# A change to a kernel

A Trainium2 kernel in Tile. Each change is traced through the code before it is run; then its result is given, and at the end why.

## The inputs

From the reference program:

~~~python
D_MODEL = 1024
BATCH = 1
SEQ = 512
DEPTH = 2
N_MIXERS = 4
N_META = 16
Q_BLOCK = 128
EPS = 1e-6
POOL_WINDOWS = (2, 4, 8, 16)
N_POOL_GROUPS = len(POOL_WINDOWS)
POOL_GROUP = D_MODEL // N_POOL_GROUPS
N_HEADS = 16
HEAD_DIM = D_MODEL // N_HEADS
MLA_HEADS = 16
MLA_Q_RANK = 384
MLA_KV_RANK = 256
MLA_NOPE = 64
MLA_ROPE = 32
MLA_V = 64
ROPE_THETA = 10000.0
D_FF = ((-(-8 * D_MODEL // 3) + 255) // 256) * 256
kernel_name = "hybrid_pool_sb_mla_fox_trunk"
_drawn_inputs = setup_inputs
def setup_inputs(seed: int = 0) -> dict:
    key = jax.random.key(seed)
    ks = jax.random.split(key, 24)
    f32 = jnp.float32
    def w(k, shape, fan_in):
        return jax.random.normal(k, shape, f32) * (fan_in ** -0.5)
    def gain(k, shape):
        return 1.0 + 0.02 * jax.random.normal(k, shape, f32)
    nA, nB, nC, nD = (_n_layers_of(m) for m in range(N_MIXERS))
    D = D_MODEL
    return {
        "x": jax.random.normal(ks[0], (BATCH, SEQ, D), f32),
        "meta": jax.random.normal(ks[1], (N_META, D), f32),
        "norm_mix": gain(ks[2], (DEPTH, D)),
        "norm_ffn": gain(ks[3], (DEPTH, D)),
        "pool_w": w(ks[4], (nA, N_POOL_GROUPS, POOL_GROUP, POOL_GROUP), POOL_GROUP),
        "pool_scale": gain(ks[5], (nA, D)),
        "sb_w_qkv": w(ks[6], (nB, D, 3 * N_HEADS * HEAD_DIM), D),
        "sb_w_o": w(ks[7], (nB, N_HEADS * HEAD_DIM, D), N_HEADS * HEAD_DIM),
        "mla_w_down": w(ks[8], (nC, D, MLA_Q_RANK + MLA_KV_RANK + MLA_ROPE), D),
        "mla_q_norm": gain(ks[9], (nC, MLA_Q_RANK)),
        "mla_kv_norm": gain(ks[10], (nC, MLA_KV_RANK)),
        "mla_w_uq": w(ks[11], (nC, MLA_Q_RANK, MLA_HEADS * (MLA_NOPE + MLA_ROPE)), MLA_Q_RANK),
        "mla_w_ukv": w(ks[12], (nC, MLA_KV_RANK, MLA_HEADS * (MLA_NOPE + MLA_V)), MLA_KV_RANK),
        "mla_w_o": w(ks[13], (nC, MLA_HEADS * MLA_V, D), MLA_HEADS * MLA_V),
        "fox_w_qkvf": w(ks[14], (nD, D, 3 * N_HEADS * HEAD_DIM + N_HEADS), D),
        "fox_b_f": 2.0 + 0.5 * jax.random.normal(ks[15], (nD, N_HEADS), f32),
        "fox_w_o": w(ks[16], (nD, N_HEADS * HEAD_DIM, D), N_HEADS * HEAD_DIM),
        "ffn_w_gate": w(ks[17], (DEPTH, D, D_FF), D),
        "ffn_w_up": w(ks[18], (DEPTH, D, D_FF), D),
        "ffn_w_down": w(ks[19], (DEPTH, D_FF, D), D_FF),
        "final_norm": gain(ks[20], (D,)),
    }
def setup_inputs(seed=0):
    import zlib
    import numpy as np
    out = dict(_drawn_inputs(seed))
    spreads = {}
    factors = {'norm_mix': 2.948, 'norm_ffn': 3.562, 'pool_scale': 3.461, 'final_norm': 2.946}
    for name, (base, spread) in spreads.items():
        noise = np.random.default_rng([zlib.crc32(name.encode()), seed]).standard_normal(out[name].shape)
        drawn = base * np.exp(spread * noise) if base else spread * noise
        out[name] = __import__('jax').numpy.asarray(drawn.astype(out[name].dtype))
    for name, factor in factors.items():
        out[name] = (out[name] * factor).astype(out[name].dtype)
    return out
~~~

## The kernel

This version passes the check below.

~~~python
from contextlib import ExitStack
import concourse.bass as bass
import concourse.tile as tile
from concourse import mybir
from concourse._compat import with_exitstack
F32 = mybir.dt.float32
F32R = mybir.dt.float32r
BF16 = mybir.dt.bfloat16
AF = mybir.ActivationFunctionType
ALU = mybir.AluOpType
P = 128
D = 1024
KC = D // P
SEQ = 512
META = 16
L = SEQ + META
HALF = L // 2
NH = 16
HD = 64
FF = 2816
NF = FF // P
EPS = 1e-6
WINDOWS = (2, 4, 8, 16)
BAND = 272
BOFF = 16
ROUNDS = ((0, 4), (4, 8), (8, 12), (12, 16), (16, 20), (20, 22))
NA = 1
BLK_OFF = (0, 144, 416, 832)
STRIP = 1360
LAST = (143, 415, 831, 1359)
def f32(ap):
    return ap.bitcast(F32)
@with_exitstack
def trunk(ctx: ExitStack, tc: tile.TileContext, x, meta, norm_mix, norm_ffn, pool_w, pool_scale, w_qkv, w_o,
          w_gate, w_up, w_down, final_norm, c_ident, c_band, c_mband, c_mask, out):
    nc = tc.nc
    const = ctx.enter_context(tc.tile_pool(name="const", bufs=1))
    main = ctx.enter_context(tc.tile_pool(name="main", bufs=1))
    small = ctx.enter_context(tc.tile_pool(name="small", bufs=2))
    psum = ctx.enter_context(tc.tile_pool(name="psum", bufs=1, space=bass.MemoryType.PSUM))
    turn = [0]
    NBLK = 29
    def blk(name, dt=F32, n=L):
        return main.tile([P, n], dt, tag="blk", name=name, bufs=NBLK)
    def ps(name, kind=None):
        if kind is None:
            kind = ("a" * NA + "b" * (4 - NA))[turn[0] % 4]
            turn[0] += 1
        return psum.tile([P, 2, 512], F32, tag="ps" + kind, name=name, bufs={"a": NA, "b": 4 - NA}[kind])
    def h2(t):
        return t.rearrange("p (a b) -> p a b", a=2)
    def wraw(src, name, eng=None):
        n, m = src.shape[1], src.shape[2]
        raw = main.tile([P, n * m], F32, tag="wraw", name=name, bufs=3)
        v = raw.rearrange("p (a b) -> p a b", a=n)
        (eng or nc.sync).dma_start(out=v, in_=src)
        return v
    def wsplit(v, name):
        n, m = v.shape[1], v.shape[2]
        hi = main.tile([P, n * m], F32R, tag="whi", name=name + "h", bufs=4)
        lo = main.tile([P, n * m], F32R, tag="wlo", name=name + "l", bufs=4)
        hv = hi.rearrange("p (a b) -> p a b", a=n)
        lv = lo.rearrange("p (a b) -> p a b", a=n)
        nc.scalar.copy(hv, v)
        nc.vector.tensor_tensor(out=lv, in0=v, in1=f32(hv), op=ALU.subtract)
        return hv, lv
    class Cols:
        def __init__(self, src, name, n=2):
            self.src, self.name, self.n, self.c = src, name, n, -1
        def unit(self, c):
            if c // self.n != self.c:
                self.c = c // self.n
                w = self.n * P
                self.raw = wraw(self.src[:, self.c * w:(self.c + 1) * w].rearrange("(k p) f -> p k f", p=P),
                                f"{self.name}r{self.c}")
            o = (c % self.n) * P
            return wsplit(self.raw[:, :, o:o + P], f"{self.name}{c}")
    def mm3(outs, wh, wl, xh, xl, start, stop, more=False):
        for i, (w, xx) in enumerate(((wh, xh), (wh, xl), (wl, xh))):
            for o, sl in outs:
                nc.tensor.matmul(o, lhsT=w, rhs=xx[:, sl], start=start and i == 0, stop=stop and i == 2,
                                 skip_group_check=more)
    AB = (slice(0, HALF), slice(HALF, L))
    TOK = slice(META, L)
    def ab(pt):
        return [(pt[:, 0, :HALF], AB[0]), (pt[:, 1, :HALF], AB[1])]
    ident = const.tile([P, P], F32, name="ident")
    identb = const.tile([P, P], BF16, name="identb")
    ones = const.tile([P, P], F32, name="ones")
    maskb = const.tile([P, 144], BF16, name="maskb")
    epst = const.tile([P, 1], F32, name="epst")
    gains = const.tile([P, 48], F32, name="gains")
    nc.vector.memset(ones, 1.0)
    nc.vector.memset(epst, EPS)
    hT = [blk(f"h{c}") for c in range(KC)]
    def rstd_of(ss, n, name, scale=1.0 / D):
        v = small.tile([P, 8], F32, tag="rsv", name=name + "v")[:, :n]
        r = small.tile([P, 8], F32, tag="rsr", name=name + "r")[:, :n]
        t = small.tile([P, 8], F32, tag="rst", name=name + "t")[:, :n]
        nc.vector.tensor_scalar(v, ss, scale, EPS, op0=ALU.mult, op1=ALU.add)
        nc.scalar.activation(t, v, AF.Sqrt)
        nc.vector.reciprocal(r, t)
        nc.vector.tensor_tensor(out=t, in0=r, in1=r, op=ALU.mult)
        nc.vector.tensor_tensor(out=t, in0=t, in1=v, op=ALU.mult)
        nc.vector.tensor_scalar(t, t, -0.5, 1.5, op0=ALU.mult, op1=ALU.add)
        nc.vector.tensor_tensor(out=r, in0=r, in1=t, op=ALU.mult)
        return r
    STARTS = (0, 128, 256, 384, 400)
    def norm_parts(gcol, name):
        uh, ul = [], []
        for c in range(KC):
            a, b = blk(f"{name}uh{c}", F32R), blk(f"{name}ul{c}", F32R)
            g = gains[:, gcol + c:gcol + c + 1]
            nc.scalar.activation(a, hT[c], AF.Copy, scale=g)
            nc.vector.scalar_tensor_tensor(b, hT[c], g, f32(a), op0=ALU.mult, op1=ALU.subtract)
            uh.append(a)
            ul.append(b)
        acc = blk(name + "acc")
        for c in range(KC):
            if c == 0:
                nc.scalar.activation(acc, hT[c], AF.Square)
            else:
                sq = blk(f"{name}sq{c}")
                nc.scalar.activation(sq, hT[c], AF.Square)
                nc.vector.tensor_tensor(out=acc, in0=acc, in1=sq, op=ALU.add)
        return uh, ul, acc
    def norm_bcast(acc, name, kind):
        pb = ps(name + "pb", kind)
        pss = pb[:, 1, 64:72]
        for j, s in enumerate(STARTS):
            nc.tensor.matmul(pss[:, j:j + 1], lhsT=acc[:, s:s + P], rhs=ones[:, 0:1], start=True, stop=True)
        ss = small.tile([P, 8], F32, tag="rss", name=name + "ss")[:, :5]
        nc.vector.tensor_copy(ss, pss[:, 0:5])
        r = rstd_of(ss, 5, name)
        for j, s in enumerate(STARTS):
            dg = small.tile([P, P], F32, tag="dg", name=name + "dg")
            nc.vector.tensor_scalar(dg, ident, r[:, j:j + 1], None, op0=ALU.mult)
            lo = s if j < 4 else 512
            n = P if j < 4 else META
            o = pb[:, 0, lo:lo + n] if j < 4 else pb[:, 1, 0:n]
            nc.tensor.matmul(o, lhsT=ones, rhs=dg[:, lo - s:lo - s + n], start=True, stop=True)
        rb = blk(name + "rb")
        nc.vector.tensor_copy(rb[:, 0:512], pb[:, 0, :])
        nc.vector.tensor_copy(rb[:, 512:L], pb[:, 1, 0:META])
        return rb
    with tc.tile_pool(name="start", bufs=1) as sp:
        nc.scalar.activation(sp.tile([P, 1], F32, name="warm"), epst, AF.Sqrt)
        xt = [sp.tile([P, D], F32, name=f"x{i}") for i in range(4)]
        mt = sp.tile([META, D], F32, name="mt")
        band_raw = sp.tile([P, 4 * BAND], F32, name="bandr")
        mband = sp.tile([META, 4, 32], F32, name="mband")
        grow = sp.tile([48, P], F32, name="grow")
        mask_raw = sp.tile([P, 144], F32, name="maskr")
        pwr = main.tile([P, 2, 4, 256], F32, tag="wraw", name="pwr", bufs=3)
        for i in range(4):
            nc.sync.dma_start(out=xt[i], in_=x[0, i * P:(i + 1) * P, :])
            if i == 0:
                nc.scalar.dma_start(out=mt, in_=meta)
                nc.scalar.dma_start(out=ident, in_=c_ident)
        nc.sync.dma_start(out=band_raw, in_=c_band)
        for i, (r0, src) in enumerate(((0, norm_mix), (16, norm_ffn), (32, pool_scale))):
            nc.scalar.dma_start(out=grow[r0:r0 + src.shape[0] * KC], in_=src.rearrange("l (c p) -> (l c) p", p=P))
        nc.scalar.dma_start(out=grow[40:48], in_=final_norm.rearrange("(c p) -> c p", p=P))
        nc.scalar.dma_start(out=mband, in_=c_mband)
        nc.scalar.dma_start(out=mask_raw, in_=c_mask)
        for k in range(2):
            nc.sync.dma_start(out=pwr[:, k], in_=pool_w[0, :, k * P:(k + 1) * P, :].rearrange("g p d -> p g d"))
        band = sp.tile([P, 4 * BAND], F32R, name="band")
        ahs, als = [], []
        def token_norm(t, n, name, on_act):
            ss = sp.tile([P, 1], F32, name=name + "s")
            sq = sp.tile([P, D], F32, name="sqj", bufs=2)
            if on_act:
                nc.scalar.activation(sq[:n], t, AF.Square, accum_out=ss[:n])
            else:
                nc.vector.scalar_tensor_tensor(sq[:n], t, 1.0, t, op0=ALU.mult, op1=ALU.mult, accum_out=ss[:n])
            v = sp.tile([P, 1], F32, name=name + "v")
            r = sp.tile([P, 1], F32, name=name + "r")
            q = sp.tile([P, 1], F32, name=name + "q")
            nc.vector.tensor_scalar(v[:n], ss[:n], 1.0 / D, EPS, op0=ALU.mult, op1=ALU.add)
            nc.scalar.activation(q[:n], v[:n], AF.Sqrt)
            nc.vector.reciprocal(r[:n], q[:n])
            nc.vector.tensor_scalar(q[:n], r[:n], r[:n], v[:n], op0=ALU.mult, op1=ALU.mult)
            nc.vector.tensor_scalar(q[:n], q[:n], -0.5, 1.5, op0=ALU.mult, op1=ALU.add)
            nc.vector.tensor_tensor(out=r[:n], in0=r[:n], in1=q[:n], op=ALU.mult)
            return r
        for i in range(4):
            r = token_norm(xt[i], P, f"tn{i}", i % 2 == 0)
            ah = sp.tile([P, D], F32R, name=f"ah{i}")
            al = sp.tile([P, D], F32R, name=f"al{i}")
            nc.scalar.activation(ah, xt[i], AF.Copy, scale=r)
            nc.vector.scalar_tensor_tensor(al, xt[i], r, f32(ah), op0=ALU.mult, op1=ALU.subtract)
            ahs.append(ah)
            als.append(al)
            if i == 0:
                r = token_norm(mt, META, "tnm", True)
                am = sp.tile([META, D], F32, name="am")
                nc.vector.tensor_scalar(am, mt, r[:META], None, op0=ALU.mult)
        nc.vector.tensor_copy(band, band_raw)
        pg = ps("pgain")
        nc.tensor.transpose(pg[:, 0, 0:48], grow, ident[0:48, 0:48])
        nc.vector.tensor_copy(gains, pg[:, 0, 0:48])
        ph, pl = [], []
        for c in range(KC):
            g = c // 2
            cs = slice(c * P, (c + 1) * P)
            pp = ps(f"pool{c}")
            def bsl(off, n):
                o = g * BAND + BOFF + off
                return band[:, o:o + n]
            def mm2(o, i, off, n, start, stop):
                nc.tensor.matmul(o, lhsT=ahs[i][:, cs], rhs=bsl(off, n), start=start, stop=False)
                nc.tensor.matmul(o, lhsT=als[i][:, cs], rhs=bsl(off, n), start=False, stop=stop)
            mm2(pp[:, 0, 0:HALF], 0, -META, HALF, True, False)
            nc.tensor.matmul(pp[:, 0, 0:32], lhsT=am[:, cs], rhs=mband[:, g, :], start=False, stop=False)
            mm2(pp[:, 0, 144:HALF], 1, 0, 120, False, True)
            mm2(pp[:, 1, 0:HALF], 2, HALF - 272, HALF, True, False)
            mm2(pp[:, 1, 0:24], 1, 120, 24, False, False)
            mm2(pp[:, 1, 136:HALF], 3, 0, 128, False, True)
            a, b = blk(f"ph{c}", F32R), blk(f"pl{c}", F32R)
            gc = gains[:, c:c + 1]
            nc.scalar.activation(h2(a), pp[:, :, :HALF], AF.Copy, scale=gc)
            nc.vector.scalar_tensor_tensor(h2(b), pp[:, :, :HALF], gc, f32(h2(a)), op0=ALU.mult, op1=ALU.subtract)
            ph.append(a)
            pl.append(b)
            if c < 2:
                if c == 0:
                    pws = []
                pws.append(wsplit(pwr[:, c], f"pw{c}"))
        nc.vector.tensor_copy(identb, ident)
        nc.vector.tensor_copy(maskb, mask_raw)
        for c in range(KC):
            g, d = c // 2, c % 2
            cs = slice(c * P, (c + 1) * P)
            pt = ps(f"xT{c}")
            nc.tensor.transpose(pt[:, 0, 0:META], mt[:, cs], ident[0:META, 0:META])
            for i in range(3):
                nc.tensor.transpose(pt[:, 0, META + i * P:META + (i + 1) * P], xt[i][:, cs], ident)
            nc.tensor.transpose(pt[:, 1, 0:P], xt[3][:, cs], ident)
            pm = ps(f"mix{c}")
            for k in range(2):
                ds = slice(d * P, (d + 1) * P)
                mm3(ab(pm), pws[k][0][:, g, ds], pws[k][1][:, g, ds], ph[2 * g + k], pl[2 * g + k], k == 0, k == 1)
            nc.scalar.copy(hT[c][:, 0:400], pt[:, 0, 0:400])
            nc.scalar.copy(hT[c][:, 400:L], pt[:, 1, 0:P])
            nc.vector.scalar_tensor_tensor(h2(hT[c]), pm[:, :, :HALF], gains[:, 32 + c:33 + c], h2(hT[c]),
                                           op0=ALU.mult, op1=ALU.add)
    def ffn(layer, gcol, after=None):
        full = layer == 0
        t0 = 0 if full else META
        n = (L - t0) // 2
        nt = 2 * n
        tok = slice(t0, L)
        halves = (slice(t0, t0 + n), slice(t0 + n, L))
        sh = (lambda t: t.rearrange("p (a b) -> p a b", a=2))
        rows = {"gate": w_gate[layer], "up": w_up[layer], "down": w_down[layer]}
        raws = {}
        def raw_gu(kind, f):
            if f % 2 == 0:
                raws[kind] = wraw(rows[kind][:, f * P:(f + 2) * P].rearrange("(k p) f -> p k f", p=P),
                                  f"r{kind}{layer}_{f}")
            return raws[kind][:, :, (f % 2) * P:(f % 2 + 1) * P]
        def down(r, c, hid):
            f0, f1 = ROUNDS[r]
            nf = f1 - f0
            if c % 4 == 0:
                raws["down"] = wraw(rows["down"][f0 * P:f1 * P, c * P:(c + 4) * P].rearrange("(k p) f -> p k f", p=P),
                                    f"rd{layer}_{r}_{c}")
            dh, dl = wsplit(raws["down"][:, :, (c % 4) * P:(c % 4 + 1) * P], f"wd{layer}_{r}_{c}")
            if full:
                pd = ps(f"pd{r}_{c}")
                o = [(pd[:, i, :n], slice(i * n, (i + 1) * n)) for i in range(2)]
                dv, hv = pd[:, :, :n], sh(hT[c])
            else:
                if c % 2 == 0:
                    raws["pd"] = ps(f"pd{r}_{c}")
                dv, hv = raws["pd"][:, c % 2, :], hT[c][:, tok]
                o = [(dv, slice(0, nt))]
            for j in range(nf):
                mm3(o, dh[:, j, :], dl[:, j, :], hid[j][0], hid[j][1], j == 0, j == nf - 1)
            nc.vector.tensor_tensor(out=hv, in0=dv, in1=hv, op=ALU.add)
        with tc.tile_pool(name=f"ffn{layer}", bufs=1) as fp:
            def wk(name):
                return fp.tile([P, HALF], F32, tag="wk", name=name, bufs=8)[:, :n]
            def split_hid(f, hd):
                hh, hl = blk(f"hh{f}", F32R)[:, :nt], blk(f"hl{f}", F32R)[:, :nt]
                nc.scalar.copy(hh, hd)
                nc.vector.tensor_tensor(out=hl, in0=hd, in1=f32(hh), op=ALU.subtract)
                return hh, hl
            def plain(f):
                parts = [wsplit(raw_gu(kind, f), f"w{kind}{f}") for kind in ("gate", "up")]
                if full:
                    pts = [ps(f"pg{f}", "b"), ps(f"pu{f}", "b")]
                    outs = [[(t[:, i, :n], halves[i]) for i in range(2)] for t in pts]
                    vals = [t[:, :, :n] for t in pts]
                    v = sh
                else:
                    t = ps(f"pgu{f}", "b")
                    outs = [[(t[:, i, :], tok)] for i in range(2)]
                    vals = [t[:, i, :] for i in range(2)]
                    v = lambda t: t
                for o, (wh, wl) in zip(outs, parts):
                    for k in range(KC):
                        mm3(o, wh[:, k, :], wl[:, k, :], uh[k], ul[k], k == 0, k == KC - 1)
                if f == 0:
                    fst.append(norm_bcast(acc, f"fb{layer}", "a"))
                rb = fst[0]
                g, sg, u = blk(f"g{f}")[:, :nt], blk(f"sg{f}")[:, :nt], blk(f"u{f}")[:, :nt]
                nc.vector.tensor_tensor(out=v(g), in0=vals[0], in1=v(rb[:, tok]), op=ALU.mult)
                nc.scalar.activation(sg, g, AF.Sigmoid)
                nc.vector.tensor_tensor(out=v(u), in0=vals[1], in1=v(rb[:, tok]), op=ALU.mult)
                nc.vector.tensor_tensor(out=g, in0=g, in1=sg, op=ALU.mult)
                nc.vector.tensor_tensor(out=u, in0=g, in1=u, op=ALU.mult)
                return split_hid(f, u)
            xh = [fp.tile([P, 4, HALF], F32R, name=f"xh{i}")[:, :, :n] for i in range(7)]
            xl = [fp.tile([P, 4, HALF], F32R, name=f"xl{i}")[:, :, :n] for i in range(7)]
            def operands():
                rb = fst[0]
                for m in range(4):
                    xn = []
                    for c in (m, m + 4):
                        t = blk(f"xn{c}")
                        nc.vector.scalar_tensor_tensor(t[:, tok], hT[c][:, tok], gains[:, gcol + c:gcol + c + 1],
                                                       rb[:, tok], op0=ALU.mult, op1=ALU.mult)
                        xn.append(t)
                    b11, b12, b21, b22 = [t[:, s] for t in xn for s in halves]
                    t1, t2, t3, t4 = [wk(f"t{i}") for i in range(4)]
                    for o, a, b in ((t1, b12, b11), (t2, b22, t1), (t3, b22, b12), (t4, b21, t2)):
                        nc.vector.tensor_tensor(out=o, in0=a, in1=b, op=ALU.subtract)
                    for i, o in enumerate((b11, t2, t1, b21, t3, b22, t4)):
                        nc.scalar.copy(xh[i][:, m, :], o)
                        nc.vector.tensor_tensor(out=xl[i][:, m, :], in0=o, in1=f32(xh[i][:, m, :]), op=ALU.subtract)
            def strassen(f):
                g, u = raw_gu("gate", f), raw_gu("up", f)
                a11, a12, a21, a22 = g[:, 0:4], g[:, 4:8], u[:, 0:4], u[:, 4:8]
                s21 = fp.tile([P, 8, P], F32, tag="sums", name="s21", bufs=3)
                s34 = fp.tile([P, 8, P], F32, tag="sums", name="s34", bufs=3)
                s2, s1, s3, s4 = s21[:, 0:4], s21[:, 4:8], s34[:, 0:4], s34[:, 4:8]
                for o, a, b, op in ((s1, a21, a22, ALU.add), (s2, s1, a11, ALU.subtract), (s3, a11, a21, ALU.subtract),
                                    (s4, a12, s2, ALU.subtract)):
                    nc.gpsimd.tensor_tensor(out=o, in0=a, in1=b, op=op)
                w = []
                for i, src in enumerate((g, s21, s34, a22)):
                    wh, wl = wsplit(src, f"ws{f}_{i}")
                    w += [(wh[:, j:j + 4], wl[:, j:j + 4]) for j in range(0, src.shape[1], 4)]
                wa11, wa12, ws2, ws1, ws3, ws4, wa22 = w
                pab, pc = ps(f"pab{f}"), ps(f"pc{f}")
                pa, pb, pc = pab[:, 0, :n], pab[:, 1, :n], pc[:, 0, :n]
                def prod(o, w, i, start):
                    for k in range(4):
                        mm3([(o, slice(0, n))], w[0][:, k, :], w[1][:, k, :], xh[i][:, k, :], xl[i][:, k, :],
                            start and k == 0, k == 3, not start)
                def keep(o, name):
                    t = wk(name)
                    nc.scalar.copy(t, o)
                    return t
                prod(pa, wa11, 0, True)
                m1 = keep(pa, "m1")
                prod(pb, ws2, 1, True)
                m6 = keep(pb, "m6")
                prod(pc, ws1, 2, True)
                m5 = keep(pc, "m5")
                prod(pa, wa12, 3, False)
                prod(pb, ws3, 4, False)
                m67 = keep(pb, "m67")
                prod(pc, ws4, 5, False)
                prod(pb, wa22, 6, False)
                g, sg, u = blk(f"g{f}")[:, :nt], blk(f"sg{f}")[:, :nt], blk(f"u{f}")[:, :nt]
                a, b = slice(0, n), slice(n, nt)
                tt = nc.vector.tensor_tensor
                nc.scalar.activation(sg[:, a], pa, AF.Sigmoid)
                tt(out=g[:, a], in0=pa, in1=sg[:, a], op=ALU.mult)
                tt(out=m6, in0=m6, in1=m1, op=ALU.add)
                tt(out=g[:, b], in0=pc, in1=m6, op=ALU.add)
                nc.scalar.activation(sg[:, b], g[:, b], AF.Sigmoid)
                tt(out=u[:, a], in0=pb, in1=m1, op=ALU.add)
                tt(out=m67, in0=m67, in1=m1, op=ALU.add)
                tt(out=u[:, b], in0=m67, in1=m5, op=ALU.add)
                tt(out=g[:, b], in0=g[:, b], in1=sg[:, b], op=ALU.mult)
                tt(out=u, in0=g, in1=u, op=ALU.mult)
                return split_hid(f, u)
            uh, ul, acc = norm_parts(gcol, f"f{layer}")
            fst = []
            prev = None
            for r, (f0, f1) in enumerate(ROUNDS):
                hid = []
                for f in range(f0, f1):
                    hid.append(plain(f) if f < 2 else strassen(f))
                    if f == 1:
                        operands()
                    if prev is not None:
                        per = KC // (f1 - f0)
                        for c in range((f - f0) * per, (f - f0 + 1) * per):
                            down(r - 1, c, prev)
                prev = hid
        done = after() if after is not None else lambda c: None
        for c in range(KC):
            down(len(ROUNDS) - 1, c, prev)
            done(c)
    ffn(0, 16)
    with tc.tile_pool(name="att", bufs=1) as ap:
        uh, ul, acc = norm_parts(8, "an")
        estrip = ap.tile([P, STRIP], BF16, name="estrip")
        nc.gpsimd.memset(estrip, 0.0)
        for c in LAST:
            nc.gpsimd.memset(estrip[:, c:c + 1], 1.0)
        cq, ck, cv = (Cols(w_qkv[0, :, i * D:(i + 1) * D], n, 1) for i, n in enumerate(("wq", "wk", "wv")))
        rbs = []
        def proj(p):
            res = []
            for i, cw in enumerate((cq, ck, cv)):
                wh, wl = cw.unit(p)
                pp = ps(f"pj{p}_{i}", "a")
                for k in range(KC):
                    mm3(ab(pp), wh[:, k, :], wl[:, k, :], uh[k], ul[k], k == 0, k == KC - 1)
                if not rbs:
                    rb = norm_bcast(acc, "ab", "b")
                    r8 = blk("r8")
                    nc.vector.tensor_scalar(r8, rb, HD ** -0.5, None, op0=ALU.mult)
                    rbs.extend((r8, rb, rb))
                f = blk(f"qf{p}_{i}")
                nc.vector.tensor_tensor(out=h2(f), in0=pp[:, :, :HALF], in1=h2(rbs[i]), op=ALU.mult)
                if i < 2:
                    a, b = (ap.tile([P, L], F32R, tag="qk", name=f"qk{p}_{i}{n}", bufs=6) for n in "hl")
                    nc.scalar.copy(a, f)
                    nc.vector.tensor_tensor(out=b, in0=f, in1=f32(a), op=ALU.subtract)
                    res.append((a, b))
                else:
                    pv = ps(f"pv{p}", "b")
                    for t in range(4):
                        nc.tensor.transpose(pv[:, 0, t * P:(t + 1) * P], f[:, META + t * P:META + (t + 1) * P], ident)
                    nc.tensor.transpose(pv[0:META, 1, 0:P], f[:, 0:META], ident)
                    vv = ap.tile([P, 5, 2, 2, HD], F32R, tag="vv", name=f"vv{p}", bufs=2)
                    for n, sl, src in ((P, slice(0, 4), pv[:, 0, :].rearrange("p (t h d) -> p t h d", t=4, h=2)),
                                       (META, slice(4, 5), pv[0:META, 1, 0:P].rearrange("p (t h d) -> p t h d", t=1, h=2))):
                        nc.scalar.copy(vv[:n, sl, :, 0, :], src)
                        nc.vector.tensor_tensor(out=vv[:n, sl, :, 1, :], in0=src, in1=f32(vv[:n, sl, :, 0, :]),
                                                op=ALU.subtract)
                    res.append(vv)
            return res
        def scores(p, hd, q, k):
            hs = slice(hd * HD, (hd + 1) * HD)
            sg = ap.tile([P, STRIP], F32, tag="sg", name=f"sg{p}{hd}", bufs=2)
            kp = ap.tile([P, STRIP], F32, tag="kp", name=f"kp{p}{hd}", bufs=2)
            t1, t2 = ps(f"z1{p}{hd}", "b"), ps(f"z2{p}{hd}", "b")
            regions = ([(0, t1[:, 0, 0:144], 0, 144), (1, t1[:, 0, 144:416], 0, 272), (2, t1[:, 1, 0:416], 0, 416)],
                       [(3, t2[:, 0, 0:HALF], 0, HALF), (3, t2[:, 1, 0:HALF], HALF, L)])
            diag = {0: t1[:, 0, 16:144], 1: t1[:, 0, 288:416], 2: t1[:, 1, 272:416], 3: t2[:, 1, 136:264]}
            for tz, regs in zip((t1, t2), regions):
                for i, o, k0, k1 in regs:
                    qs = slice(META + i * P, META + (i + 1) * P)
                    last = k1 >= META + (i + 1) * P
                    for j, (a, b) in enumerate(((0, 0), (0, 1), (1, 0))):
                        nc.tensor.matmul(o, lhsT=q[a][hs, qs], rhs=k[b][hs, k0:k1], start=j == 0,
                                         stop=j == 2 and not last)
                    if last:
                        dgo = diag[i]
                        nc.tensor.matmul(dgo, lhsT=identb, rhs=maskb[:, 0:dgo.shape[1]], start=False, stop=True)
                n = 416 if tz is t1 else HALF
                o = 0 if tz is t1 else 832
                src = tz[:, :, 0:n]
                for dst, s in ((kp, -1.0), (sg, 1.0)):
                    nc.scalar.activation(dst[:, o:o + 2 * n].rearrange("p (a b) -> p a b", a=2), src, AF.Sigmoid, scale=s)
            nc.vector.tensor_tensor_scan(kp[:, ::-1], kp[:, ::-1], estrip[:, ::-1], 1.0, op0=ALU.mult, op1=ALU.max)
            nc.vector.tensor_tensor(out=sg[:, 0:STRIP - 1], in0=sg[:, 0:STRIP - 1], in1=kp[:, 1:STRIP], op=ALU.mult)
            return sg
        def attend(p, hd, sg, vv, of):
            def tr(o, i, t, n=P):
                c0 = BLK_OFF[i] + (0 if t == 0 else META + (t - 1) * P)
                nc.tensor.transpose(o, sg[:, c0:c0 + n], ident)
            p1, p2 = ps(f"t1{p}{hd}", "b"), ps(f"t2{p}{hd}", "b")
            for i in range(4):
                tr(p1[:, 0, i * P:(i + 1) * P], i, 1)
            for i in range(1, 4):
                tr(p1[:, 1, (i - 1) * P:i * P], i, 2)
            tr(p1[:, 1, 384:512], 3, 4)
            for i in range(2, 4):
                tr(p2[:, 0, (i - 2) * P:(i - 1) * P], i, 3)
            for i in range(4):
                tr(p2[0:META, 1, i * P:(i + 1) * P], i, 0, META)
            a1 = [ap.tile([P, 2, 512], F32R, tag="a1", name=f"a1{p}{hd}{n}", bufs=3) for n in "hl"]
            a2 = [ap.tile([P, 256], F32R, tag="a2", name=f"a2{p}{hd}{n}", bufs=2) for n in "hl"]
            a0 = [ap.tile([META, 512], F32R, tag="a0", name=f"a0{p}{hd}{n}", bufs=2) for n in "hl"]
            for (a, b), src in ((a1, p1), (a2, p2[:, 0, 0:256]), (a0, p2[0:META, 1, :])):
                nc.scalar.copy(a, src)
                nc.vector.tensor_tensor(out=b, in0=src, in1=f32(a), op=ALU.subtract)
            po = ps(f"po{p}{hd}", "b")
            parts = ((0, [x_[:, 0, :] for x_ in a1], 0), (1, [x_[:, 1, 0:384] for x_ in a1], 1),
                     (2, a2, 2), (3, [x_[:, 1, 384:512] for x_ in a1], 3))
            lw = vv[0:META, 4, hd].rearrange("p a d -> p (a d)")
            for j in range(2):
                nc.tensor.matmul(po[:, 0, :], lhsT=lw, rhs=a0[j], start=j == 0, stop=False)
            for t, aa, i0 in parts:
                lw = vv[:, t, hd].rearrange("p a d -> p (a d)")
                for j in range(2):
                    nc.tensor.matmul(po[:, 0, i0 * P:512], lhsT=lw, rhs=aa[j], start=False, stop=t == 3 and j == 1)
            sh = ap.tile([HD, SEQ], F32, tag="sh", name=f"sh{p}{hd}", bufs=1)
            nc.scalar.copy(sh, po[HD:P, 0, :])
            nc.vector.tensor_tensor(out=of[hd * HD:(hd + 1) * HD], in0=po[0:HD, 0, :], in1=sh, op=ALU.add)
        osp = {}
        def finish(p, of):
            a, b = (ap.tile([P, SEQ], F32R, tag="os", name=f"os{p}{n}", bufs=10) for n in "hl")
            nc.scalar.copy(a, of)
            nc.vector.tensor_tensor(out=b, in0=of, in1=f32(a), op=ALU.subtract)
            osp[p] = (a, b)
        def wo(p0, p1):
            n = p1 - p0
            cw = Cols(w_o[0][p0 * P:p1 * P, :], f"wo{p0}")
            for c in range(KC):
                wh, wl = cw.unit(c)
                if c % 2 == 0:
                    pw = ps(f"pw{p0}_{c}", "a")
                for j in range(n):
                    mm3([(pw[:, c % 2, :], slice(0, SEQ))], wh[:, j, :], wl[:, j, :], *osp[p0 + j], j == 0, j == n - 1)
                nc.vector.tensor_tensor(out=hT[c][:, TOK], in0=pw[:, c % 2, :], in1=hT[c][:, TOK], op=ALU.add)
        cur = proj(0)
        for p in range(NH // 2):
            (q, k, vv) = cur
            of = ap.tile([P, SEQ], F32, tag="of", name=f"of{p}", bufs=1)
            s0 = scores(p, 0, q, k)
            s1 = scores(p, 1, q, k)
            attend(p, 0, s0, vv, of)
            attend(p, 1, s1, vv, of)
            finish(p, of)
            if p + 1 < NH // 2:
                cur = proj(p + 1)
            if p == 2:
                wo(0, 3)
        wo(3, 6)
        wo(6, 8)
    box = {}
    def final():
        fin = ctx.enter_context(tc.tile_pool(name="fin", bufs=1))
        ot = box["ot"] = fin.tile([P, 4, D], F32, name="ot")
        def chunk(c):
            hv = hT[c][:, TOK]
            hg = blk(f"hg{c}")[:, :SEQ]
            sq = blk(f"fsq{c}")[:, :SEQ]
            nc.scalar.activation(hg, hv, AF.Copy, scale=gains[:, 40 + c:41 + c])
            nc.scalar.activation(sq, hv, AF.Square)
            if c:
                nc.vector.tensor_tensor(out=box["acc"], in0=box["acc"], in1=sq, op=ALU.add)
            else:
                box["acc"] = sq
            pt = ps(f"fo{c}")
            for i in range(4):
                nc.tensor.transpose(pt[:, 0, i * P:(i + 1) * P], hg[:, i * P:(i + 1) * P], ident)
            nc.scalar.copy(ot[:, :, c * P:(c + 1) * P], pt[:, 0, :].rearrange("p (t d) -> p t d", t=4))
        return chunk
    ffn(1, 24, final)
    ot, acc = box["ot"], box["acc"]
    pss = ps("fss")
    for i in range(4):
        nc.tensor.matmul(pss[:, 0, i:i + 1], lhsT=acc[:, i * P:(i + 1) * P], rhs=ones[:, 0:1], start=True, stop=True)
    r = rstd_of(pss[:, 0, 0:4], 4, "fin")
    for i in range(4):
        if i % 2 == 0:
            nc.vector.tensor_scalar(ot[:, i, :], ot[:, i, :], r[:, i:i + 1], None, op0=ALU.mult)
        else:
            nc.scalar.activation(ot[:, i, :], ot[:, i, :], AF.Copy, scale=r[:, i:i + 1])
        (nc.sync if i % 2 == 0 else nc.scalar).dma_start(out=out[0, i * P:(i + 1) * P, :], in_=ot[:, i, :])
def _consts(np):
    ident = np.eye(P, dtype=np.float32)
    p = np.arange(P)[:, None]
    band = np.zeros((P, len(WINDOWS), BAND), np.float32)
    d = np.arange(BAND)[None, :] - BOFF - p
    mband = np.zeros((META, len(WINDOWS), 32), np.float32)
    t = np.arange(32)[None, :]
    s = np.arange(META)[:, None]
    for g, w in enumerate(WINDOWS):
        band[:, g] = ((d >= 0) & (d < w)) * np.float32(1.0 / w) - (d == 0)
        cnt = np.minimum(t + 1, w).astype(np.float32)
        mband[:, g] = ((t >= s) & (t - s < w)) / cnt - (t == s)
    mask = np.where(np.arange(144)[None, :] >= p, np.float32(-1e30), np.float32(0.0))
    return {"c_ident": ident, "c_band": band.reshape(P, -1), "c_mband": mband, "c_mask": mask}
_INS = ["x", "meta", "norm_mix", "norm_ffn", "pool_w", "pool_scale", "sb_w_qkv", "sb_w_o", "ffn_w_gate", "ffn_w_up",
        "ffn_w_down", "final_norm"]
def kernel(**inputs):
    import numpy as np
    import concourse.bacc as bacc
    from concourse.bass_utils import run_bass_kernel_spmd
    nc = bacc.Bacc("TRN2", target_bir_lowering=False, num_devices=1)
    arrays, args = {}, []
    for name, a in [(n, inputs[n]) for n in _INS] + list(_consts(np).items()):
        a = np.ascontiguousarray(a)
        arrays[f"in_{name}_dram"] = a
        args.append(nc.dram_tensor(f"in_{name}_dram", a.shape, mybir.dt.from_np(a.dtype), kind="ExternalInput").ap())
    args.append(nc.dram_tensor("out_0_dram", (1, SEQ, D), F32, kind="ExternalOutput").ap())
    with tile.TileContext(nc) as tc:
        trunk(tc, *args)
    r = run_bass_kernel_spmd(nc, [arrays], core_ids=[0])
    return r.results[0]["out_0_dram"]
~~~

## The check

Each version is built for the chip and then run in the instruction-level simulator with its race detector on. The run must end, and the outputs must be finite and agree with the reference within bounds. A version can fail by a data race, a semaphore race, a deadlock, NaN or inf, wrong values, a read of memory that it has not written, or a refusal by the build. The simulator fills memory that was never written with NaN and refuses most reads of bytes that still belong to an earlier tile. Tile gives a tile its slot at its first write; tiles of one tag take their slots in the order in which the code first writes them, while other ready work may be reordered; a deadlock over slots is found when the kernel is built.

## Change 1, to the kernel above

~~~diff
--- before.py
+++ after.py
@@ -21,10 +21,12 @@
 NF = FF // P
 EPS = 1e-6
 WINDOWS = (2, 4, 8, 16)
-BAND = 272
-BOFF = 16
+BAND = 528
+BOFF = 144
 ROUNDS = ((0, 4), (4, 8), (8, 12), (12, 16), (16, 20), (20, 22))
 NA = 1
+RUSH = 600
+PLAIN = 4
 BLK_OFF = (0, 144, 416, 832)
 STRIP = 1360
 LAST = (143, 415, 831, 1359)
@@ -147,7 +149,9 @@
         nc.scalar.activation(sp.tile([P, 1], F32, name="warm"), epst, AF.Sqrt)
         xt = [sp.tile([P, D], F32, name=f"x{i}") for i in range(4)]
         mt = sp.tile([META, D], F32, name="mt")
-        band_raw = sp.tile([P, 4 * BAND], F32, name="bandr")
+        band_raw = sp.tile([P, 4, 144], F32, name="bandr")
+        zero = sp.tile([P, 4, 144], F32, name="zero")
+        nc.gpsimd.memset(zero, 0.0)
         mband = sp.tile([META, 4, 32], F32, name="mband")
         grow = sp.tile([48, P], F32, name="grow")
         mask_raw = sp.tile([P, 144], F32, name="maskr")
@@ -165,27 +169,22 @@
         nc.scalar.dma_start(out=mask_raw, in_=c_mask)
         for k in range(2):
             nc.sync.dma_start(out=pwr[:, k], in_=pool_w[0, :, k * P:(k + 1) * P, :].rearrange("g p d -> p g d"))
-        band = sp.tile([P, 4 * BAND], F32R, name="band")
+        band = sp.tile([P, 4, BAND], F32R, name="band")
         ahs, als = [], []
-        def token_norm(t, n, name, on_act):
-            ss = sp.tile([P, 1], F32, name=name + "s")
+        ss = sp.tile([P, 5], F32, name="ss")
+        nc.vector.memset(ss, 1.0)
+        for i, t in enumerate((xt[0], mt, xt[1], xt[2], xt[3])):
+            n = t.shape[0]
+            j = (0, 4, 1, 2, 3)[i]
             sq = sp.tile([P, D], F32, name="sqj", bufs=2)
-            if on_act:
-                nc.scalar.activation(sq[:n], t, AF.Square, accum_out=ss[:n])
+            if i in (0, 1, 3):
+                nc.scalar.activation(sq[:n], t, AF.Square, accum_out=ss[:n, j:j + 1])
             else:
-                nc.vector.scalar_tensor_tensor(sq[:n], t, 1.0, t, op0=ALU.mult, op1=ALU.mult, accum_out=ss[:n])
-            v = sp.tile([P, 1], F32, name=name + "v")
-            r = sp.tile([P, 1], F32, name=name + "r")
-            q = sp.tile([P, 1], F32, name=name + "q")
-            nc.vector.tensor_scalar(v[:n], ss[:n], 1.0 / D, EPS, op0=ALU.mult, op1=ALU.add)
-            nc.scalar.activation(q[:n], v[:n], AF.Sqrt)
-            nc.vector.reciprocal(r[:n], q[:n])
-            nc.vector.tensor_scalar(q[:n], r[:n], r[:n], v[:n], op0=ALU.mult, op1=ALU.mult)
-            nc.vector.tensor_scalar(q[:n], q[:n], -0.5, 1.5, op0=ALU.mult, op1=ALU.add)
-            nc.vector.tensor_tensor(out=r[:n], in0=r[:n], in1=q[:n], op=ALU.mult)
-            return r
+                nc.vector.scalar_tensor_tensor(sq[:n], t, 1.0, t, op0=ALU.mult, op1=ALU.mult,
+                                               accum_out=ss[:n, j:j + 1])
+        rx = rstd_of(ss, 5, "rx")
         for i in range(4):
-            r = token_norm(xt[i], P, f"tn{i}", i % 2 == 0)
+            r = rx[:, i:i + 1]
             ah = sp.tile([P, D], F32R, name=f"ah{i}")
             al = sp.tile([P, D], F32R, name=f"al{i}")
             nc.scalar.activation(ah, xt[i], AF.Copy, scale=r)
@@ -193,10 +192,12 @@
             ahs.append(ah)
             als.append(al)
             if i == 0:
-                r = token_norm(mt, META, "tnm", True)
                 am = sp.tile([META, D], F32, name="am")
-                nc.vector.tensor_scalar(am, mt, r[:META], None, op0=ALU.mult)
-        nc.vector.tensor_copy(band, band_raw)
+                nc.vector.tensor_scalar(am, mt, rx[:META, 4:5], None, op0=ALU.mult)
+        nc.vector.tensor_copy(band[:, :, 0:BOFF], zero)
+        nc.vector.tensor_copy(band[:, :, BOFF:BOFF + 144], band_raw)
+        nc.vector.tensor_copy(band[:, :, BOFF + 144:BOFF + 288], zero)
+        nc.vector.tensor_copy(band[:, :, BOFF + 288:], zero[:, :, 0:BAND - BOFF - 288])
         pg = ps("pgain")
         nc.tensor.transpose(pg[:, 0, 0:48], grow, ident[0:48, 0:48])
         nc.vector.tensor_copy(gains, pg[:, 0, 0:48])
@@ -206,17 +207,16 @@
             cs = slice(c * P, (c + 1) * P)
             pp = ps(f"pool{c}")
             def bsl(off, n):
-                o = g * BAND + BOFF + off
-                return band[:, o:o + n]
+                return band[:, g, BOFF + off:BOFF + off + n]
             def mm2(o, i, off, n, start, stop):
                 nc.tensor.matmul(o, lhsT=ahs[i][:, cs], rhs=bsl(off, n), start=start, stop=False)
                 nc.tensor.matmul(o, lhsT=als[i][:, cs], rhs=bsl(off, n), start=False, stop=stop)
             mm2(pp[:, 0, 0:HALF], 0, -META, HALF, True, False)
             nc.tensor.matmul(pp[:, 0, 0:32], lhsT=am[:, cs], rhs=mband[:, g, :], start=False, stop=False)
-            mm2(pp[:, 0, 144:HALF], 1, 0, 120, False, True)
+            mm2(pp[:, 0, 0:HALF], 1, -144, HALF, False, True)
             mm2(pp[:, 1, 0:HALF], 2, HALF - 272, HALF, True, False)
-            mm2(pp[:, 1, 0:24], 1, 120, 24, False, False)
-            mm2(pp[:, 1, 136:HALF], 3, 0, 128, False, True)
+            mm2(pp[:, 1, 0:HALF], 1, 120, HALF, False, False)
+            mm2(pp[:, 1, 0:HALF], 3, -136, HALF, False, True)
             a, b = blk(f"ph{c}", F32R), blk(f"pl{c}", F32R)
             gc = gains[:, c:c + 1]
             nc.scalar.activation(h2(a), pp[:, :, :HALF], AF.Copy, scale=gc)
@@ -326,7 +326,7 @@
                     b11, b12, b21, b22 = [t[:, s] for t in xn for s in halves]
                     t1, t2, t3, t4 = [wk(f"t{i}") for i in range(4)]
                     for o, a, b in ((t1, b12, b11), (t2, b22, t1), (t3, b22, b12), (t4, b21, t2)):
-                        nc.vector.tensor_tensor(out=o, in0=a, in1=b, op=ALU.subtract)
+                        nc.gpsimd.tensor_tensor(out=o, in0=a, in1=b, op=ALU.subtract)
                     for i, o in enumerate((b11, t2, t1, b21, t3, b22, t4)):
                         nc.scalar.copy(xh[i][:, m, :], o)
                         nc.vector.tensor_tensor(out=xl[i][:, m, :], in0=o, in1=f32(xh[i][:, m, :]), op=ALU.subtract)
@@ -385,7 +385,7 @@
             for r, (f0, f1) in enumerate(ROUNDS):
                 hid = []
                 for f in range(f0, f1):
-                    hid.append(plain(f) if f < 2 else strassen(f))
+                    hid.append(plain(f) if f < PLAIN else strassen(f))
                     if f == 1:
                         operands()
                     if prev is not None:
@@ -418,25 +418,26 @@
                     r8 = blk("r8")
                     nc.vector.tensor_scalar(r8, rb, HD ** -0.5, None, op0=ALU.mult)
                     rbs.extend((r8, rb, rb))
-                f = blk(f"qf{p}_{i}")
-                nc.vector.tensor_tensor(out=h2(f), in0=pp[:, :, :HALF], in1=h2(rbs[i]), op=ALU.mult)
-                if i < 2:
-                    a, b = (ap.tile([P, L], F32R, tag="qk", name=f"qk{p}_{i}{n}", bufs=6) for n in "hl")
-                    nc.scalar.copy(a, f)
-                    nc.vector.tensor_tensor(out=b, in0=f, in1=f32(a), op=ALU.subtract)
-                    res.append((a, b))
-                else:
-                    pv = ps(f"pv{p}", "b")
-                    for t in range(4):
-                        nc.tensor.transpose(pv[:, 0, t * P:(t + 1) * P], f[:, META + t * P:META + (t + 1) * P], ident)
-                    nc.tensor.transpose(pv[0:META, 1, 0:P], f[:, 0:META], ident)
-                    vv = ap.tile([P, 5, 2, 2, HD], F32R, tag="vv", name=f"vv{p}", bufs=2)
-                    for n, sl, src in ((P, slice(0, 4), pv[:, 0, :].rearrange("p (t h d) -> p t h d", t=4, h=2)),
-                                       (META, slice(4, 5), pv[0:META, 1, 0:P].rearrange("p (t h d) -> p t h d", t=1, h=2))):
-                        nc.scalar.copy(vv[:n, sl, :, 0, :], src)
-                        nc.vector.tensor_tensor(out=vv[:n, sl, :, 1, :], in0=src, in1=f32(vv[:n, sl, :, 0, :]),
-                                                op=ALU.subtract)
-                    res.append(vv)
+                with tc.high_priority(offset=RUSH):
+                    f = blk(f"qf{p}_{i}")
+                    nc.vector.tensor_tensor(out=h2(f), in0=pp[:, :, :HALF], in1=h2(rbs[i]), op=ALU.mult)
+                    if i < 2:
+                        a, b = (ap.tile([P, L], F32R, tag="qk", name=f"qk{p}_{i}{n}", bufs=6) for n in "hl")
+                        nc.scalar.copy(a, f)
+                        nc.vector.tensor_tensor(out=b, in0=f, in1=f32(a), op=ALU.subtract)
+                        res.append((a, b))
+                    else:
+                        pv = ps(f"pv{p}", "b")
+                        for t in range(4):
+                            nc.tensor.transpose(pv[:, 0, t * P:(t + 1) * P], f[:, META + t * P:META + (t + 1) * P], ident)
+                        nc.tensor.transpose(pv[0:META, 1, 0:P], f[:, 0:META], ident)
+                        vv = ap.tile([P, 5, 2, 2, HD], F32R, tag="vv", name=f"vv{p}", bufs=2)
+                        for n, sl, src in ((P, slice(0, 4), pv[:, 0, :].rearrange("p (t h d) -> p t h d", t=4, h=2)),
+                                           (META, slice(4, 5), pv[0:META, 1, 0:P].rearrange("p (t h d) -> p t h d", t=1, h=2))):
+                            nc.scalar.copy(vv[:n, sl, :, 0, :], src)
+                            nc.vector.tensor_tensor(out=vv[:n, sl, :, 1, :], in0=src, in1=f32(vv[:n, sl, :, 0, :]),
+                                                    op=ALU.subtract)
+                        res.append(vv)
             return res
         def scores(p, hd, q, k):
             hs = slice(hd * HD, (hd + 1) * HD)
@@ -562,8 +563,8 @@
 def _consts(np):
     ident = np.eye(P, dtype=np.float32)
     p = np.arange(P)[:, None]
-    band = np.zeros((P, len(WINDOWS), BAND), np.float32)
-    d = np.arange(BAND)[None, :] - BOFF - p
+    band = np.zeros((P, len(WINDOWS), 144), np.float32)
+    d = np.arange(144)[None, :] - p
     mband = np.zeros((META, len(WINDOWS), 32), np.float32)
     t = np.arange(32)[None, :]
     s = np.arange(META)[:, None]
@@ -572,7 +573,7 @@
         cnt = np.minimum(t + 1, w).astype(np.float32)
         mband[:, g] = ((t >= s) & (t - s < w)) / cnt - (t == s)
     mask = np.where(np.arange(144)[None, :] >= p, np.float32(-1e30), np.float32(0.0))
-    return {"c_ident": ident, "c_band": band.reshape(P, -1), "c_mband": mband, "c_mask": mask}
+    return {"c_ident": ident, "c_band": band, "c_mband": mband, "c_mask": mask}
 _INS = ["x", "meta", "norm_mix", "norm_ffn", "pool_w", "pool_scale", "sb_w_qkv", "sb_w_o", "ffn_w_gate", "ffn_w_up",
         "ffn_w_down", "final_norm"]
 def kernel(**inputs):
~~~

### Trace

1. Hunks in diff order.
 - Constants: `BAND` 272→528, `BOFF` 16→144; new `RUSH = 600` and `PLAIN = 4`; `NBLK = 29` is unchanged.
 - Start pool: `band_raw` becomes `[P,4,144]`; new `zero [P,4,144]` with a gpsimd memset; `band` becomes `[P,4,528]`.
 - `token_norm` goes away. One `ss [P,5]`, five square-sums, and one `rstd_of(ss, 5, "rx")` using tags rsv, rsr and rst.
 - `am` scales by `rx[:META, 4:5]`; four vector copies fill `band`.
 - `bsl` indexes the 3-D band; the pool matmuls for chunks 1 and 3 now cover 264 columns in banks 0 and 1 of `pp`.
 - `operands()`: the four subtractions move from vector to gpsimd.
 - `ffn`: `plain(f) if f < PLAIN`, so f = 2 and 3 become plain. Touches tags blk, psb, whi and wlo.
 - `proj`: the tail goes under `tc.high_priority(offset=RUSH)`.
 - `_consts`: c_band becomes (128,4,144), with d = col - p.

2. Band fill. The writes cover 0:144, 144:288, 288:432 and 432:528 (`zero[:, :, 0:96]`), which is all 528 columns. The raw block needs columns up to 127 + 15 = 142, and it has 144. Are any `bsl` reads outside? Chunk 0 off -16: 128..392. Chunk 1 off -144: 0..264. Chunk 2 off -8: 136..400. Chunk 1 off 120: 264..528, the exact end. Chunk 3 off -136: 8..272. All are inside and written.

3. Band values. Column 144+x holds f(x-p). Chunk 1 begins at L position 144, so the first half needs off = -144 and the second 264-144 = 120. Chunk 3 begins at 400, so 264-400 = -136. All match. Bank 0 has start on the first full-width product and stop on the last chunk-1 product. Bank 1 has start on chunk 2 and stop on chunk 3. Added products outside the old ranges are with written zeros, so they add 0.

4. Norm statistics. `ss` is memset to 1.0, then column j = 0,4,1,2,3 takes xt0, mt, xt1, xt2, xt3. `rx[:, i:i+1]` and `rx[:META, 4:5]` read the matching columns. Rows 16..127 of column 4 hold 1.0, so Sqrt and reciprocal stay finite. Did the old accumulator start from prior contents? The old `ss` was never written beforehand and the simulator fills such bytes with NaN, so the accumulator output overwrites; the memset does not add 1. The Newton step is the same formula. `rx` sits in rsr with 2 slots, and the next holder is the ffn norm. It closes.

5. Space, start pool, bytes per partition: x 16384, ah 16384, al 16384, mt 4096, am 4096, sqj 8192, band 8448, raw 2304, zero 2304, mband, grow and mask 1600: about 80.2 KB. main: blk 29*2112 = 61248, wraw 3*8192 = 24576, whi and wlo 32768, total 118592. const and small add about 3 KB. The sum is near 202 KB of about 213 KB. It fits by more than 5 KiB.

6. gpsimd subtractions. Inputs are `xn` slices and `wk` tiles, all F32 in SBUF; outputs are `wk`. No PSUM operand, so the Trainium skill's ban on GpSimd touching PSUM ("PSUM — Partial Sum Buffer") is not met. t2 reads t1 in the same partitions and Tile supplies the semaphores. Legal.

7. PLAIN = 4. `plain(2)` and `plain(3)` run `mm3(o, wh[:, k, :], wl[:, k, :], uh[k], ul[k], ...)`. So all 16 `uh`/`ul` tiles keep readers until the up product of f = 3. Formerly the last reader was f = 1. The question: do 29 blk slots carry this?

8. Count in layer 0. `hT` 8, `uh` 8, `ul` 8 gives 24. acc dies when `norm_bcast` has read it; `rb` takes 1 and lives on in `fst[0]`: 25. f = 0: g, sg, u reach 28; sg and g die; u, hh0 and hl0 reach 28; u dies. Held after f = 0: 25 + 2 = 27, since hh0/hl0 wait for `down(0, ...)` in round 1.

9. f = 1. g takes the 28th and sg the 29th. u has no slot until `g*sg` is done; that multiply needs no new slot and is ready, so it can go ahead and free sg. u takes it, `u = g*u` runs, and g is freed: 28 held. hh1 takes the 29th. Then `nc.vector.tensor_tensor(out=hl, in0=hd, in1=f32(hh), op=ALU.subtract)` is the first write of hl1 and needs a 30th slot. Its input u is released only after this same instruction. hh1 is live. So hl1 waits for one of `uh`, `ul`, `hT`, `rb`, hh0 or hl0.

10. Can reordering free `uh`/`ul`? The PE needs no blk slot, so matmuls of f = 2 and 3 may run ahead. They use `ps(..., "b")`, with 4 - NA = 3 slots of 2 banks. pg1 and pu1 have been read and freed. pg2, pu2 and pg3 take all three. pu3 needs pg2 or pu2 released. pg2 is released by the write of g2 and pu2 by the write of u2, both blk first writes that stand behind hl1 in tag order. So pu3's matmuls never begin, and together they read every `uh[k]` and `ul[k]`.

11. Other ways out. hh0/hl0 are read by `down(0, c, prev)` of round 1, whose product groups also need hid[1], that is hl1, to finish, and further f = 3 work. `hT` and `rb` are read later throughout. In the previous version, f = 1 was the last `uh` reader and its own matmuls freed 16 slots before hl1; that relief is gone.

12. Would a slip of one in the count save it? After f = 1, 8 + 16 + 1 + 4 = 29 tiles are held with nothing temporary at all. `operands()` then first writes `blk(f"xn{c}")`, again ahead of g2 in tag order. It would need a slot from `uh`/`ul`, with pu3 still blocked by the three b slots. The same cycle stands there.

13. `high_priority` in `proj`: it wraps instructions whose operands are unchanged. The tiles written are f, qk, vv and pv, in the same code order. Its precise effect on the builder's ordering is not printed, and that place lies after layer 0's ffn.

14. Weighing. The band, norm and gpsimd changes close. The certain fault is the slot cycle: hl1 (blk) ← release of `uh`/`ul` ← pu3 matmuls ← a psb slot ← g2/u2 written ← hl1 and the xn tiles written. It holds on any schedule that respects tag order, and slot allocation during the build meets it before anything is simulated. The forecast is a deadlock found at the build, in layer 0's ffn at f = 1.

Verdict before the run: it deadlocks (chance of passing: 4 in 100).

### Result

The version deadlocked.

~~~text
DeadlockException: Deadlock detected!
Tile hl1_823 (needed by I-825, InstTensorTensor from kernel.py::288) is waiting for a slot of tag 'blk' of pool 'main' (bufs=29); all of that tag's slots are held by f0uh0_495, f0uh1_499, f0uh2_503, f0uh3_507, f0uh4_511, f0uh5_515, f0uh6_519, f0uh7_523, f0ul0_496, f0ul1_500, f0ul2_504, f0ul3_508, f0ul4_512, f0ul5_516, f0ul6_520, f0ul7_524, fb0rb_693, h0_75, h1_76, h2_77, h3_78, h4_79, h5_80, h6_81, h7_82, hh0_704, hh1_822, hl0_705, u1_816.
Tile rgate0_6_1562 (needed by I-1563, InstDMACopy from kernel.py::58) is waiting for a slot of tag 'wraw' of pool 'main' (bufs=3); all of that tag's slots are held by rd0_0_0_1307, rgate0_4_1170, rup0_4_1172.
Tile pu3_1061 (needed by I-1110, InstMatmult from kernel.py::83) is waiting for a slot of tag 'psb' of pool 'psum' (bufs=3); all of that tag's slots are held by pg2_942, pg3_1060, pu2_943.
Tile ws4_3h_1192 (needed by I-1194, InstTensorCopy from kernel.py::66) is waiting for a slot of tag 'whi' of pool 'main' (bufs=4); all of that tag's slots are held by ws4_0h_1180, ws4_1h_1184, ws4_2h_1188, wup3h_1056.
If the tiles on a line above must be live at the same time, raise bufs= for their tag or give some of them another tag.
  line 590, in kernel: with tile.TileContext(nc) as tc:
~~~

## Trying a fix

Steps 9, 10 and 12 found this: hl1_823 lacks a slot among 29 "blk" holders, u1_816 included, while pu3_1061 waits on pg2_942, pg3_1060 and pu2_943. Giving plain's g, sg and u their own tag lets g2 be written and spares NBLK.

~~~diff
--- before.py
+++ after.py
@@ -306,5 +306,5 @@
                     fst.append(norm_bcast(acc, f"fb{layer}", "a"))
                 rb = fst[0]
-                g, sg, u = blk(f"g{f}")[:, :nt], blk(f"sg{f}")[:, :nt], blk(f"u{f}")[:, :nt]
+                g, sg, u = (fp.tile([P, L], F32, tag="gsu", name=f"{s}{f}", bufs=3)[:, :nt] for s in ("g", "sg", "u"))
                 nc.vector.tensor_tensor(out=v(g), in0=vals[0], in1=v(rb[:, tok]), op=ALU.mult)
                 nc.scalar.activation(sg, g, AF.Sigmoid)
~~~

Through hl1, blk holds 8 + 16 + 1 + 4 = 29. The xn tiles may wait, but g2 no longer stands behind them, so pg2 is released, pu3 runs and 16 slots return. Three gsu slots suffice, since sg dies before u is written. They add 6336 bytes to an ffn peak near 201.5 KB, under about 208 KiB. Priority ordering in proj and the widened pool products remain untested risks. Chance of passing: 86 in 100.

The patched version passed the check.

The run confirms that three "gsu" slots break the cycle and that the added 6336 bytes fit; the patched version was not run on a chip. The patch cures the fault for the check and gives up no line of the change, though `g`, `sg` and `u` of `plain` now rotate through three slots. The reason given for three slots was wrong: in the code the first write of `u` comes before `g*sg`, the last read of `sg`. Three slots suffice because they hold `g`, `sg` and `u` at once. Another place would be the `xn` tiles, but moving them alone would leave `g2` behind `hl1`. The pass covers `proj` and the band together; neither was tested alone.

## Why change 1 failed

The deciding rule is given with the check: a tile takes its slot at its first write, and tiles of one tag are first written in code order. So `g2` could not take a `blk` slot before `hl1`, whatever else was ready.

Before the change, `pu1` was the last reader of `uh` and `ul`. Its matmuls waited on no later `blk` tile, so 16 slots came free before `hl1` had to be written.

On a chip. The build stops while the instructions are being ordered, so no program exists and nothing reaches a chip.

The trace in hindsight. The forecast of a deadlock was right, and by the real cause. Steps 7 to 10 decided it, and they hold: the readers extended to f = 3, the 27 tiles held after f = 0, and `hl1` with no slot. Step 12 also holds: with 29 held, `xn` would have met the same cycle. Step 13 left the effect of `high_priority` open, and the deadlock could not settle that. The patched version keeps those lines and the band, norm and gpsimd changes, and it passed, so none of them hid a second fault that the check finds.

To carry over. When a change adds iterations that read long-lived tiles, count that tag's live slots at each first write before the new last reader. Then check whether that reader itself waits, here through slots in PSUM, on anything that comes only after later first writes of the same tag.
